# A change to a kernel

A Trainium2 kernel in Tile. Each change is traced through the code before it is run; then its result is given, and at the end why.

## The inputs

From the reference program:

~~~python
D_MODEL = 2048
BATCH = 1
SEQ = 256
DEPTH = 2
N_MIXERS = 2
N_ATTN_LAYERS = (DEPTH + N_MIXERS - 1) // N_MIXERS
N_RNN_LAYERS = DEPTH // N_MIXERS
GRID_W = 64
ROPE_THETA = 10000.0
HEAD_DIM = 128
N_Q_HEADS = D_MODEL // HEAD_DIM
N_KV_HEADS = 4
GQA_GROUP = N_Q_HEADS // N_KV_HEADS
Q_BLOCK = 128
ROPE_AXIS_DIM = HEAD_DIM // 2
ROPE_FREQS = ROPE_AXIS_DIM // 2
QKV_DIM = (N_Q_HEADS + 2 * N_KV_HEADS) * HEAD_DIM
D_RNN = D_MODEL
RNN_BLOCK_W = 256
RNN_BLOCKS = D_RNN // RNN_BLOCK_W
CONV_W = 4
CONV_LEFT = 2
CONV_RIGHT = CONV_W - 1 - CONV_LEFT
LRU_C = 8.0
D_FF = -(-8 * D_MODEL // (3 * 256)) * 256
EPS = 1e-6
kernel_name = "hybrid_axial_gqa_rglru_encoder"
_drawn_inputs = setup_inputs
def setup_inputs(seed: int = 0) -> dict:
    key = jax.random.key(seed)
    ks = jax.random.split(key, 24)
    f32 = jnp.float32
    def nrm(k, shape, fan_in):
        return jax.random.normal(k, shape, f32) * (fan_in ** -0.5)
    def small(k, shape, scale=0.01):
        return jax.random.normal(k, shape, f32) * scale
    u = jax.random.uniform(ks[15], (N_RNN_LAYERS, 2, D_RNN), f32, minval=0.9, maxval=0.999)
    s_lam = u ** (1.0 / LRU_C)
    rnn_lambda = jnp.log(s_lam) - jnp.log1p(-s_lam)
    return {
        "x": jax.random.normal(ks[0], (BATCH, SEQ, D_MODEL), f32),
        "norm_mix": 1.0 + small(ks[1], (DEPTH, D_MODEL), 0.02),
        "norm_ffn": 1.0 + small(ks[2], (DEPTH, D_MODEL), 0.02),
        "attn_w_qkv": nrm(ks[3], (N_ATTN_LAYERS, D_MODEL, QKV_DIM), D_MODEL),
        "attn_q_gain": 1.0 + small(ks[4], (N_ATTN_LAYERS, HEAD_DIM), 0.02),
        "attn_k_gain": 1.0 + small(ks[5], (N_ATTN_LAYERS, HEAD_DIM), 0.02),
        "attn_w_o": nrm(ks[6], (N_ATTN_LAYERS, N_Q_HEADS * HEAD_DIM, D_MODEL), N_Q_HEADS * HEAD_DIM),
        "rnn_w_in": nrm(ks[7], (N_RNN_LAYERS, D_MODEL, 2 * D_RNN), D_MODEL),
        "rnn_conv_w": nrm(ks[8], (N_RNN_LAYERS, CONV_W, D_RNN), CONV_W),
        "rnn_conv_b": small(ks[9], (N_RNN_LAYERS, D_RNN)),
        "rnn_w_a": nrm(ks[10], (N_RNN_LAYERS, 2, RNN_BLOCKS, RNN_BLOCK_W, RNN_BLOCK_W), RNN_BLOCK_W),
        "rnn_b_a": small(ks[11], (N_RNN_LAYERS, 2, D_RNN)),
        "rnn_w_i": nrm(ks[12], (N_RNN_LAYERS, 2, RNN_BLOCKS, RNN_BLOCK_W, RNN_BLOCK_W), RNN_BLOCK_W),
        "rnn_b_i": small(ks[13], (N_RNN_LAYERS, 2, D_RNN)),
        "rnn_lambda": rnn_lambda,
        "rnn_w_out": nrm(ks[14], (N_RNN_LAYERS, D_RNN, D_MODEL), D_RNN),
        "ffn_w_gate": nrm(ks[16], (DEPTH, D_MODEL, D_FF), D_MODEL),
        "ffn_w_up": nrm(ks[17], (DEPTH, D_MODEL, D_FF), D_MODEL),
        "ffn_w_down": nrm(ks[18], (DEPTH, D_FF, D_MODEL), D_FF),
    }
def setup_inputs(seed=0):
    import zlib
    import numpy as np
    out = dict(_drawn_inputs(seed))
    spreads = {}
    factors = {'norm_mix': 3.765,
     'norm_ffn': 2.669,
     'attn_q_gain': 8.0,
     'attn_k_gain': 8.0,
     'rnn_b_a': 44.938,
     'rnn_b_i': 32.626,
     'rnn_conv_b': 3.228}
    for name, (base, spread) in spreads.items():
        noise = np.random.default_rng([zlib.crc32(name.encode()), seed]).standard_normal(out[name].shape)
        drawn = base * np.exp(spread * noise) if base else spread * noise
        out[name] = __import__('jax').numpy.asarray(drawn.astype(out[name].dtype))
    for name, factor in factors.items():
        out[name] = (out[name] * factor).astype(out[name].dtype)
    return out
~~~

## The kernel

This version passes the check below.

~~~python
from contextlib import ExitStack
from functools import partial
import numpy as np
import concourse.bacc as bacc
import concourse.bass as bass
import concourse.tile as tile
from concourse import mybir
from concourse._compat import with_exitstack
from concourse.bass_utils import run_bass_kernel_spmd
F32 = mybir.dt.float32
F32R = mybir.dt.float32r
AF = mybir.ActivationFunctionType
ALU = mybir.AluOpType
AX = mybir.AxisListType
P = 128
S = 256
D = 2048
KT = D // P
NQ = 16
NKV = 4
GROUP = NQ // NKV
NBLK = 8
DFF = 5632
PARTS = [16, 14, 14]
HALF = 8
CHUNK = HALF * P
WIDE = 512
NW = D // WIDE
COMMON = {"nsq", "ssq", "nm", "nr", "rsq_s"}
EPS = 1e-6
LRU_C = 8.0
GRID_W = 64
WARM = 11
FIRST = 26
ONES = 12
NORM = 9
TURN = 8
SPREAD = 22
ROTATE = (6, 10, 14, 18)
KEYS = (42, 45, 48, 51)
VALUE = 30
USUAL = (17, 22, 17, 8, 9)
LATE = ((10, 23, 15, 13, 9), (5, 15, 17, 9, 5))
GATE_BUFS = 4
WHEN = (18, 25, 32, 39, 42, 46, 50, 54, 58, 60, 62, 64, 66, 70, 74)
WHEN_LAST = (5, 9, 13, 17, 19, 20, 21, 24, 24, 25, 26, 27, 33, 39, 39)
PK = {}
_o = 0
for _n, _w in (
    ("norm_mix", 32), ("gains", 2), ("norm_ffn", 32), ("conv_w", 64), ("conv_b", 16),
    ("b_a", 32), ("b_i", 32), ("lam", 32),
):
    PK[_n] = _o
    _o += _w
PKW = _o
PK0 = 34
AXES = [64 * a + 32 * h + f for h in range(2) for a in range(2) for f in range(32)]
@with_exitstack
def trunk(ctx, tc, w, out):
    nc = tc.nc
    act, dve, pool, pe, sync = nc.scalar, nc.vector, nc.gpsimd, nc.tensor, nc.sync
    cst = ctx.enter_context(tc.tile_pool(name="cst", bufs=1))
    wp = ctx.enter_context(tc.tile_pool(name="wp", bufs=3))
    xp = ctx.enter_context(tc.tile_pool(name="xp", bufs=16))
    tp = ctx.enter_context(tc.tile_pool(name="tp", bufs=2))
    scope = [tp]
    ps_a = ctx.enter_context(tc.tile_pool(name="ps_a", bufs=4, space=bass.MemoryType.PSUM))
    ps_m = ctx.enter_context(tc.tile_pool(name="ps_m", bufs=4, space=bass.MemoryType.PSUM))
    uid = [0]
    def nm(s):
        uid[0] += 1
        return f"{s}_{uid[0]}"
    def tmp(tag, shape=(P, S), dt=F32, bufs=2):
        pl = tp if tag in COMMON else scope[-1]
        return pl.tile(list(shape), dt, tag=tag, name=nm(tag), bufs=bufs)
    newest = {}
    def follow(i, j):
        tc.add_manual_dep(
            i.ins, j.ins.name,
            mybir.DependencyInfo(mybir.DependencyClass.NoSync, mybir.DependencyReason.DATA),
            reason="order",
        )
    def load_half(src, pieces=1, then=None):
        raw = wp.tile([P, CHUNK], F32, tag="raw", name=nm("raw"), bufs=5)
        hi = wp.tile([P, CHUNK], F32R, tag="hi", name=nm("hi"), bufs=5)
        lo = wp.tile([P, CHUNK], F32R, tag="lo", name=nm("lo"), bufs=5)
        newest["load"] = sync.dma_start(out=raw.rearrange("p (a b) -> p a b", a=src.shape[1]), in_=src)
        for i in range(pieces):
            sl = slice(i * CHUNK // pieces, (i + 1) * CHUNK // pieces)
            if i == pieces - 1 and then:
                then()
            newest["cast"] = act.copy(hi[:, sl], raw[:, sl])
            dve.tensor_tensor(lo[:, sl], raw[:, sl], hi[:, sl].bitcast(F32), ALU.subtract)
        return hi, lo
    def halves(src):
        return [src[:, a : a + HALF, :] for a in range(0, KT, HALF)]
    def pairs(src):
        return [src[c] for c in range(src.shape[0])]
    def out_order(src):
        groups = [pairs(src[g]) for g in range(NW)]
        return groups[0][:-1] + groups[1][:-1] + groups[0][-1:] + groups[1][-1:] + sum(groups[2:], [])
    def ffn_order(l):
        at = np.cumsum([0] + PARTS) // 2
        units = [pairs(w[f"w_gu{l}"][i]) for i in range(at[-1])]
        seq = units[: at[1]]
        for p in range(len(PARTS)):
            more = units[at[p + 1] : at[p + 2]] if p + 1 < len(PARTS) else []
            seq += more[:1] + [pairs(w[f"w_down{l}_{p}"][g]) for g in range(NW)] + more[1:]
        return sum(seq, [])
    order = [w["w_k"][i] for i in range(2 * KT // 4)]
    order += sum((halves(w["w_qv"][h % 20]) for h in range(NQ, NQ + 20)), [])
    order += out_order(w["w_o"]) + ffn_order(0)
    for b in range(-1, NBLK):
        xin = range(2 * b + 2, 2 * b + 4) if b + 1 < NBLK else []
        yin = range(KT + 2 * b, KT + 2 * b + 2) if b >= 0 else []
        both = [halves(w["w_in"][c]) for c in (*xin, *yin)]
        order += sum(zip(*both), ()) if b < 0 else sum(both, [])
    order += out_order(w["w_out"]) + ffn_order(1)
    taken = [0]
    def half():
        n = taken[0]
        taken[0] += 1
        if n == 0:
            return load_half(order[n], 2, partial(load_x, 0, 4))
        if n < KT // 2 and n % 2 == 0:
            load_x(2 * n, 4)
        if n == KT // 2 - 2:
            load_tables()
        got = load_half(order[n])
        if n == KT // 2 + 1:
            follow(sync.dma_start(out=x_tm, in_=w["xt"]), newest["load"])
        if n in (KT // 2 + 2, KT // 2 + 3):
            token_squares(n - KT // 2 - 2)
        return got
    def narrow():
        hi, lo = half()
        return [(hi[:, i * P : (i + 1) * P], lo[:, i * P : (i + 1) * P]) for i in range(HALF)]
    clock = [0]
    waiting = []
    def later(delay, fn):
        waiting.append((clock[0] + delay, fn))
    def step():
        clock[0] += 1
        due = [i for i, (t, _) in enumerate(waiting) if t <= clock[0]]
        if due:
            waiting.pop(due[0])[1]()
    def flush():
        while waiting:
            waiting.pop(0)[1]()
    def new_acc():
        return ps_a.tile([P, 2 * S], F32, tag="acc", name=nm("acc"))
    TURNED = ((0, 0), (0, 1), (1, 1), (1, 0))
    def blocks(acc, wt, xs, k0, total=KT):
        for i in range(0, len(wt), 2):
            last = k0 + i + 2 == total
            for n, (j, part) in enumerate(TURNED):
                k, w, stop = k0 + i + j, wt[i + j][part], last and n == 3
                if part:
                    pe.matmul(acc[:, S:], w, xs[k][:, :S], start=False, stop=stop)
                else:
                    pe.matmul(acc, w, xs[k], start=(k == 0), stop=stop)
                if n % 2:
                    step()
    def project(xs):
        acc = new_acc()
        for k0 in range(0, len(xs), HALF):
            blocks(acc, narrow(), xs, k0, len(xs))
        return acc
    def three(o, hi, lo, x, start, stop):
        pe.matmul(o, hi, x[:, :S], start=start, stop=False)
        pe.matmul(o, hi, x[:, S:], start=False, stop=False)
        pe.matmul(o, lo, x[:, :S], start=False, stop=stop)
    def project_sums(xs, n):
        banks = [new_acc() for _ in range(n)]
        for k0 in range(0, KT, HALF):
            for bank in banks:
                for k, (hi, lo) in enumerate(narrow(), k0):
                    three(bank[:, :S], hi, lo, xs[k], k == 0, k == KT - 1)
                    step()
        return [(bank[:, :S], bank[:, S:]) for bank in banks]
    def wide(accs, xs, k0, total):
        hi, lo = half()
        for j in range(CHUNK // WIDE):
            k = k0 + j
            wh, wl = (t[:, j * WIDE : (j + 1) * WIDE] for t in (hi, lo))
            for a in range(2):
                xh, xl = xs[k][:, a * P : (a + 1) * P], xs[k][:, S + a * P : S + (a + 1) * P]
                pe.matmul(accs[a], xh, wh, start=k == 0, stop=False)
                pe.matmul(accs[a], xl, wh, start=False, stop=False)
                step()
                pe.matmul(accs[a], xh, wl, start=False, stop=k == total - 1)
                step()
    def wide_project(xs, total):
        accs = [new_acc() for _ in range(2)]
        for k0 in range(0, total, 2):
            wide(accs, xs, k0, total)
        return accs
    def add_residual(g, accs, norm):
        for a in range(2):
            o = x_tm[:, a, g * WIDE : (g + 1) * WIDE]
            dve.tensor_tensor(o, o, accs[a], ALU.add)
        if norm is not None:
            norm.add(g)
    def output(xs, ready, norm, close):
        front = [[new_acc() for _ in range(2)] for _ in range(2)]
        for accs in front:
            for k0 in range(0, ready, 2):
                wide(accs, xs, k0, KT)
        flush()
        close()
        for g in range(NW):
            if g < 2:
                wide(front[g], xs, ready, KT)
            add_residual(g, front[g] if g < 2 else wide_project(xs, KT), norm)
        norm.finish()
    def evac(acc, tag):
        t = tmp(tag, bufs=4)
        act.copy(t, acc[:, S:])
        dve.tensor_tensor(t, acc[:, :S], t, ALU.add)
        return t
    def split(dst, src):
        dve.tensor_copy(dst[:, :S], src)
        dve.tensor_tensor(dst[:, S:], src, dst[:, :S].bitcast(F32), ALU.subtract)
    x_tm = cst.tile([P, 2, D], F32, tag="x", name="x")
    ident = cst.tile([P, P], F32, tag="ident", name="ident")
    pk = cst.tile([P, PKW], F32, tag="pk", name="pk")
    at = ctx.enter_context(ExitStack())
    ap = at.enter_context(tc.tile_pool(name="ap", bufs=2))
    scope.append(ap)
    xq = [ap.tile([P, 4, S], F32, tag=f"xq{k}", name=f"xq{k}", bufs=1) for k in range(KT // 4)]
    cn = ap.tile([P, 2 * S], F32, tag="cn", name="cn", bufs=1)
    ones = cst.tile([P, P], F32, tag="ones", name="ones")
    act.dma_start(out=pk[:, :PK0], in_=w["pk"][:, :PK0])
    pool.memset(ones, 1.0)
    idle = ps_m.tile([P, P], F32, tag="pm", name=nm("pm"))
    for i in range(WARM):
        pe.matmul(idle, ones, ones, start=True, stop=True)
    rope_c, rope_s = cn[:, :S], cn[:, S:]
    def col(name, i):
        o = PK[name] + i
        return pk[:, o : o + 1]
    class Norm:
        def __init__(self, gname, gofs):
            self.g = (gname, gofs)
            self.xs = []
            self.ss = tmp("ssq", (P, 2, NW))
        def scale(self, src):
            k = len(self.xs)
            g = col(self.g[0], self.g[1] + k)
            t = xp.tile([P, 2 * S], F32R, tag="xg", name=nm("xg"), bufs=16)
            act.activation(t[:, :S], src, AF.Copy, scale=g)
            dve.scalar_tensor_tensor(t[:, S:], src, g, t[:, :S].bitcast(F32), ALU.mult, ALU.subtract)
            self.xs.append(t)
        def square(self, g, a):
            sq = tmp("nsq", (P, WIDE))
            o = x_tm[:, a, g * WIDE : (g + 1) * WIDE]
            return act.activation(sq, o, AF.Square, accum_out=self.ss[:, a, g : g + 1])
        def add(self, g):
            later(TURN, partial(self.turn, g))
            for a in range(2):
                self.square(g, a)
        def turn(self, g):
            for i in range(2):
                pst = ps_m.tile([P, 2, S], F32, tag="pm", name=nm("pm"))
                for j in range(2):
                    c = g * WIDE + (2 * i + j) * P
                    for a in range(2):
                        pe.transpose(pst[:, j, a * P : (a + 1) * P], x_tm[:, a, c : c + P], ident)
                for j in range(2):
                    self.scale(pst[:, j, :])
        def mean(self):
            ms = tmp("nm", (P, 2))
            dve.tensor_reduce(ms, self.ss, AX.X, ALU.add)
            return ms
        def finish(self):
            ms = self.mean()
            dve.tensor_scalar(ms, ms, 1.0 / D, EPS, ALU.mult, ALU.add)
            self.r = rsqrt(ms, "nr")
        def spread(self):
            dg, pst = tmp("dg", bufs=1), ps_m.tile([P, 2 * S], F32, tag="pm", name=nm("pm"))
            for a in range(2):
                sl = slice(a * P, a * P + P)
                dve.tensor_scalar(dg[:, sl], ident, self.r[:, a : a + 1], None, ALU.mult)
                pe.matmul(pst[:, sl], ones, dg[:, sl], start=True, stop=True)
            self.row = tmp("row", bufs=1)
            act.copy(self.row, pst[:, :S])
    def rsqrt(v, tag):
        shape = v.shape
        r = tmp(tag, shape)
        t = tmp("rsq_t" if shape[1] == S else "rsq_s", shape)
        table_act(t, v, AF.Ln)
        table_act(r, t, AF.Exp, scale=-0.5)
        dve.tensor_tensor(t, v, r, ALU.mult)
        dve.scalar_tensor_tensor(t, t, -0.5, r, ALU.mult, ALU.mult)
        dve.scalar_tensor_tensor(r, t, 1.5, r, ALU.add, ALU.mult)
        return r
    prev = [None]
    def table_op(i):
        if prev[0] is not None:
            follow(i, prev[0])
        prev[0] = i
    def table_act(*a, **k):
        table_op(act.activation(*a, **k))
    def ln_exp_tables():
        table_op(act.preload_act_table_set("natural_log_exp_and_others"))
    ln_exp_tables()
    n0 = Norm("norm_mix", 0)
    def load_x(k0, n):
        a = k0 % 4
        sync.dma_start(out=xq[k0 // 4][:, a : a + n, :], in_=w["x"][:, k0 : k0 + n, :])
        for k in range(n):
            n0.scale(xq[k0 // 4][:, a + k, :])
    eb = ap.tile([P, S], F32, tag="eb", name="eb", bufs=1)
    ebt = ap.tile([P, 2], F32, tag="ebt", name="ebt", bufs=1)
    gq = ap.tile([P, 1], F32, tag="gq", name="gq", bufs=1)
    rope = []
    r_t = []
    def token_squares(g):
        for i in range(NW):
            follow(n0.square(2 * g + i // 2, i % 2), newest["cast"])
    def load_tables():
        sync.dma_start(out=cn, in_=w["cn"][:, : 2 * S])
        sync.dma_start(out=ident, in_=w["cn"][:, 2 * S :])
        dve.tensor_scalar(gq, col("gains", 0), float(P) ** -0.5, None, ALU.mult)
        tabs = [ap.tile([P, S], F32, tag=f"rope{k}", name=f"rope{k}", bufs=1) for k in range(2)]
        for t, src in zip(tabs, (rope_c, rope_s)):
            act.activation(t, src, AF.Copy, scale=gq)
        for src in (rope_c, rope_s):
            act.activation(src, src, AF.Copy, scale=col("gains", 1))
        rope.extend([tabs, (rope_c, rope_s)])
    def first_rms():
        ms = n0.mean()
        dve.tensor_scalar(ebt, ms, EPS / D, EPS * EPS, ALU.mult, ALU.add)
        dg = eb
        for a in range(2):
            dve.tensor_scalar(dg[:, a * P : (a + 1) * P], ident, ebt[:, a : a + 1], None, ALU.mult)
        dve.tensor_scalar(ms, ms, 1.0 / D, EPS, ALU.mult, ALU.add)
        r_t.append(rsqrt(ms, "rt0"))
        keys_values()
        def over_tokens():
            pst = ps_m.tile([P, 2 * S], F32, tag="pm", name=nm("pm"))
            for a in range(2):
                sl = slice(a * P, a * P + P)
                pe.matmul(pst[:, sl], ones, dg[:, sl], start=True, stop=True)
            act.copy(eb, pst[:, :S])
        later(ONES, over_tokens)
    k_acc = [new_acc() for _ in range(NKV)]
    for i in range(2 * KT // 4):
        wt = narrow()
        for j in range(2):
            blocks(k_acc[2 * (i % 2) + j], wt[4 * j : 4 * j + 4], n0.xs, 4 * (i // 2))
    later(FIRST, first_rms)
    def rope_sum(y, tabs, dst, eng=pool):
        c, s = tabs
        b = tmp("hb")
        for i in range(2):
            j = 1 - i
            eng.tensor_tensor(b[64 * j : 64 * j + 64], y[64 * i : 64 * i + 64], s[64 * i : 64 * i + 64], ALU.mult)
        eng.tensor_tensor(dst, y, c, ALU.mult)
        eng.tensor_tensor(dst, dst, b, ALU.add)
    def key(h, acc):
        y = evac(acc, "hy")
        sq = tmp("hsq" if h < 2 else "hq")
        pair = tmp("pr", (P, 2, S)) if h % 2 == 0 else None
        kf.extend([pair[:, i, :] for i in range(2)] if pair is not None else [])
        def rotate():
            act.activation(sq, y, AF.Square)
            rope_sum(y, rope[1], kf[h], dve)
        def stage():
            pst = ps_m.tile([P, 2 * S], F32, tag="pm", name=nm("pm"))
            pe.matmul(pst[:, :S], ones, sq, start=True, stop=True)
            v = tmp("fg")
            dve.scalar_tensor_tensor(v, pst[:, :S], 1.0 / P, eb, ALU.mult, ALU.add)
            dve.tensor_tensor(kf[h], kf[h], rsqrt(v, "fu"), ALU.mult)
            split(kT[h], kf[h])
        later(ROTATE[h], rotate)
        later(KEYS[h], stage)
    kf = []
    kT, vt = [], []
    def keys_values():
        kv = [ap.tile([P, 2, 2 * S], F32R, tag=f"xq{k}", name=f"kv{k}", bufs=1) for k in range(KT // 4)]
        kT.extend(kv[h // 2][:, h % 2, :] for h in range(NKV))
        vt.extend(kv[2 + h // 2][:, h % 2, :].rearrange("p (a b d) -> p a b d", a=2, b=2) for h in range(NKV))
    for h in range(NKV):
        key(h, k_acc[h])
    def value(h, acc):
        t = evac(acc, "hy")
        def stage():
            pst = ps_m.tile([P, 2 * S], F32, tag="pm", name=nm("pm"))
            for a in range(2):
                pe.transpose(pst[:, a * P : (a + 1) * P], t[:, a * P : (a + 1) * P], ident)
            for a in range(2):
                src, r = pst[:, a * P : (a + 1) * P], r_t[0][:, a : a + 1]
                act.activation(vt[h][:, 0, a, :], src, AF.Copy, scale=r)
                dve.scalar_tensor_tensor(vt[h][:, 1, a, :], src, r, vt[h][:, 0, a, :].bitcast(F32), ALU.mult, ALU.subtract)
        later(VALUE, stage)
    for h in range(NKV):
        value(h, project(n0.xs))
    sync.dma_start(out=pk[:, PK0:], in_=w["pk"][:, PK0:])
    def attend(h, acc, dst):
        late = h >= NQ - 1
        eng = dve if late else pool
        d_sum, d_sc, d_turn, d_val, d_split = LATE[h - NQ] if h >= NQ - 2 else USUAL
        g = h // GROUP
        y = evac(acc, "hy")
        q = tmp("hq")
        rope_sum(y, rope[0], q, eng)
        qs = tmp("qs", (P, 2 * S), F32R)
        ms = tmp("ms", (P, 2))
        def sums():
            yt = ps_m.tile([P, 2, P], F32, tag="pm", name=nm("pm"))
            for a in range(2):
                pe.transpose(yt[:, a, :], y[:, a * P : (a + 1) * P], ident)
            for a in range(2):
                act.activation(yt[:, a, :], yt[:, a, :], AF.Square, accum_out=ms[:, a : a + 1])
        def scores():
            sc = ps_m.tile([P, 2, S], F32, tag="pm", name=nm("pm"))
            for a in range(2):
                three(sc[:, a, :], qs[:, a * P : (a + 1) * P], qs[:, S + a * P : S + (a + 1) * P], kT[g], True, True)
            v = tmp("hv2", (P, 2))
            dve.scalar_tensor_tensor(v, ms, 1.0 / P, ebt, ALU.mult, ALU.add)
            f = rsqrt(v, "hf2")
            mx = tmp("mx", (P, 2))
            dve.tensor_reduce(mx, sc, AX.X, ALU.max, negate=True)
            dve.tensor_tensor(mx, mx, f, ALU.mult)
            pr = tmp("pr", (P, 2, S))
            sm = tmp("sm", (P, 2))
            for a in range(2):
                o = slice(a, a + 1)
                table_act(pr[:, a, :], sc[:, a, :], AF.Exp, bias=mx[:, o], scale=f[:, o], accum_out=sm[:, o])
            rs = tmp("rs", (P, 2))
            dve.reciprocal(rs, sm)
            for a in range(2):
                eng.tensor_scalar(pr[:, a, :], pr[:, a, :], rs[:, a : a + 1], 1.0, ALU.mult, ALU.mult)
            def turn():
                pt = ps_m.tile([P, 2, S], F32, tag="pm", name=nm("pm"))
                for b in range(2):
                    for a in range(2):
                        pe.transpose(pt[:, b, a * P : (a + 1) * P], pr[:, a, b * P : (b + 1) * P], ident)
                pT = tmp("pT", (P, 2, 2 * S), F32R)
                act.copy(pT[:, :, :S], pt)
                dve.tensor_tensor(pT[:, :, S:], pt, pT[:, :, :S].bitcast(F32), ALU.subtract)
                def values():
                    po = ps_m.tile([P, 2 * S], F32, tag="pm", name=nm("pm"))
                    for b in range(2):
                        three(po[:, :S], vt[g][:, 0, b, :], vt[g][:, 1, b, :], pT[:, b, :], b == 0, b == 1)
                    split(dst, po[:, :S])
                later(d_val, values)
            later(d_turn, turn)
        later(d_split, partial(split, qs, q))
        later(d_sum, sums)
        later(d_sc, scores)
    def act_pair():
        return xp.tile([P, 2, 2 * S], F32R, tag="act", name=nm("act"), bufs=9)
    def act_tiles(n):
        return [t[:, i, :] for t in [act_pair() for _ in range(n // 2)] for i in range(2)]
    o_t = act_tiles(NQ)
    for h in range(NQ):
        attend(h, project(n0.xs), o_t[h])
    cs = cst.tile([P, 32], F32, tag="cs", name="cs")
    ncs = cst.tile([P, 32], F32, tag="ncs", name="ncs")
    def decay_constants():
        lam = pk[:, PK["lam"] : PK["lam"] + 32]
        e, s, s2, q = (tmp(f"lr{i}", (P, 32), bufs=1) for i in range(4))
        dve.tensor_scalar(s, lam, -1.0, None, ALU.mult)
        dve.tensor_tensor(e, lam, s, ALU.max)
        table_act(e, e, AF.Exp, scale=-1.0)
        dve.tensor_scalar(s2, e, 2.0, None, ALU.add)
        dve.reciprocal(s2, s2)
        dve.tensor_tensor(e, e, s2, ALU.mult)
        dve.tensor_tensor(s2, e, e, ALU.mult)
        dve.tensor_scalar(q, s2, 2.0 / 15.0, 2.0 / 13.0, ALU.mult, ALU.add)
        for d in (11, 9, 7, 5, 3, 1):
            dve.tensor_tensor(q, q, s2, ALU.mult)
            dve.tensor_scalar(q, q, 2.0 / d, None, ALU.add)
        dve.tensor_tensor(q, q, e, ALU.mult)
        dve.scalar_tensor_tensor(q, s, 0.0, q, ALU.max, ALU.add)
        dve.tensor_scalar(cs, q, LRU_C, None, ALU.mult)
        dve.tensor_scalar(ncs, q, -LRU_C, None, ALU.mult)
    def end_attention():
        decay_constants()
        at.close()
        scope.pop()
    nf = Norm("norm_ffn", 0)
    output(o_t, KT - 2, nf, end_attention)
    def ffn(norm, nxt):
        ft = ExitStack()
        scope.append(ft.enter_context(tc.tile_pool(name="fp", bufs=2)))
        def unit():
            accs = wide_project(norm.xs, KT)
            h, t = tmp("fh", (P, 2, S)), act_pair()
            for a in range(2):
                r = norm.r[:, a : a + 1]
                sg = tmp("fs")
                table_act(sg, accs[a][:, :S], AF.Silu, scale=r)
                dve.scalar_tensor_tensor(h[:, a, :], accs[a][:, S:], r, sg, ALU.mult, ALU.mult)
            turned, ht = tmp("ft", (P, 2, S)), tmp("ht", (P, 2, S))
            dve.transpose(turned, h)
            for i in range(4):
                of = turned[32 * i : 32 * i + 32].rearrange("p a (k j c) -> p k a j c", k=2, j=4)
                for j in range(4):
                    to = ht[32 * j : 32 * j + 32].rearrange("p k (a i c) -> p k a i c", a=2, i=4)
                    act.copy(to[:, :, :, i, :], of[:, :, :, j, :])
            act.copy(t[:, :, :S], ht)
            dve.tensor_tensor(t[:, :, S:], ht, t[:, :, :S].bitcast(F32), ALU.subtract)
            return [t[:, 0, :], t[:, 1, :]]
        hid = sum((unit() for _ in range(PARTS[0] // 2)), [])
        for p in range(len(PARTS)):
            last = p == len(PARTS) - 1
            cur = hid
            hid = [] if last else unit()
            for g in range(NW):
                add_residual(g, wide_project(cur, PARTS[p]), nxt if last else None)
                if last and nxt is None:
                    sl = slice(g * WIDE, (g + 1) * WIDE)
                    for a in range(2):
                        sync.dma_start(out=out[:, a, sl], in_=x_tm[:, a, sl])
            if not last:
                hid += sum((unit() for _ in range(PARTS[p + 1] // 2 - 1)), [])
        if nxt is not None:
            nxt.finish()
        scope.pop()
        ft.close()
    nr = Norm("norm_mix", KT)
    ffn(nf, nr)
    rt = ctx.enter_context(ExitStack())
    scope.append(rt.enter_context(tc.tile_pool(name="rp", bufs=2)))
    later(SPREAD, nr.spread)
    def conv_branch(ct, bank):
        acc, run = bank
        b = tmp("cb", (P, S + 4))
        pool.memset(b[:, 0:2], 0.0)
        pool.memset(b[:, S + 2 : S + 4], 0.0)
        dve.tensor_tensor(b[:, 2 : S + 2], acc, nr.row, ALU.mult)
        xc = tmp("xc", bufs=4)
        act.activation(run, b[:, 0:S], AF.Identity, bias=col("conv_b", ct), scale=col("conv_w", ct))
        for k in range(1, 4):
            o = xc if k == 3 else run
            dve.scalar_tensor_tensor(o, b[:, k : k + S], col("conv_w", KT * k + ct), run, ALU.mult, ALU.add)
        xs = tmp("xs", (P, 2 * S), F32R, bufs=4)
        split(xs, xc)
        return xc, xs
    def gelu_branch(ct):
        acc, y = project_sums(nr.xs, 1)[0]
        if ct >= KT - 2:
            y = tmp("gl")
        dve.tensor_tensor(y, acc, nr.row, ALU.mult)
        return y
    gate_w = {}
    def load_gates(n):
        if n >= 4 * NBLK:
            return
        b, g = divmod(n, 4)
        lo = tmp("glo", (P, 4, P), F32R, bufs=GATE_BUFS)
        hi = tmp("ghi", (P, 4, P), F32R, bufs=GATE_BUFS)
        raw = tmp("graw", (P, 4, P), bufs=2)
        sync.dma_start(out=raw, in_=w["w_gates"][b, :, 4 * g : 4 * g + 4, :])
        act.copy(hi, raw)
        pool.tensor_tensor(lo, raw, hi[:].bitcast(F32), ALU.subtract)
        gate_w[n] = hi, lo
    class Block:
        def __init__(self, b):
            self.b = b
            self.eng = pool if b < NBLK - 1 else dve
            self.xcs, self.ys = [], []
            self.gate, self.th, self.hs = {}, {}, {}
        def gelu(self):
            for y in self.ys:
                table_act(y, y, AF.Gelu_apprx_tanh)
        def gates(self, g):
            b = self.b
            hi, lo = gate_w.pop(4 * b + g)
            pst = ps_m.tile([P, 2 * S], F32, tag="pm", name=nm("pm"))
            for j in range(2):
                o = pst[:, j * S : (j + 1) * S]
                for k in range(2):
                    m = 2 * k + j
                    x = self.xcs[k][1]
                    three(o, hi[:, m, :], lo[:, m, :], x, k == 0, k == 1)
            load_gates(4 * b + g + GATE_BUFS)
            for j in range(2):
                bias = col("b_a" if g < 2 else "b_i", (g % 2) * KT + 2 * b + j)
                sg = tmp(f"sg{g}")
                table_act(sg, pst[:, j * S : (j + 1) * S], AF.Sigmoid, bias=bias)
                if g >= 2:
                    pool.tensor_tensor(sg, sg, self.xcs[j][0], ALU.mult)
                else:
                    self.th[g, j] = pst[:, j * S : (j + 1) * S]
                    c = g * KT + 2 * b + j
                    table_act(self.th[g, j], sg, AF.Tanh, scale=cs[:, c : c + 1])
                self.gate[g, j] = sg
        def decay(self, d, j):
            a, th, c = self.gate[d, j], self.th[d, j], d * KT + 2 * self.b + j
            table_act(a, a, AF.Exp, scale=ncs[:, c : c + 1])
            q = tmp("sq", bufs=4)
            act.activation(q, a, AF.Square)
            dve.scalar_tensor_tensor(th, q, 1.0, th, ALU.add, ALU.mult)
        def scan(self, d, j):
            a, th = self.gate[d, j], self.th[d, j]
            table_act(th, th, AF.Sqrt)
            dve.tensor_tensor(th, th, self.gate[2 + d, j], ALU.mult)
            h = tmp("h", bufs=4)
            if d == 0:
                dve.tensor_tensor_scan(h, a, th, 0.0, ALU.mult, ALU.add)
            else:
                dve.tensor_tensor_scan(h[:, ::-1], a[:, ::-1], th[:, ::-1], 0.0, ALU.mult, ALU.add)
                self.eng.tensor_tensor(self.hs[j], self.hs[j], h, ALU.add)
            self.hs.setdefault(j, h)
        def finish(self, j):
            y = self.ys[j]
            dve.tensor_tensor(y, self.hs[j], y, ALU.mult)
            split(g_t[2 * self.b + j], y)
    g_t = act_tiles(KT)
    units = [(d, j) for j in range(2) for d in range(2)]
    blk = nxt = None
    for b in range(-1, NBLK):
        blk, nxt = nxt, Block(b + 1) if b + 1 < NBLK else None
        if blk:
            work = [partial(blk.gates, g) for g in range(4)]
            work += [partial(blk.decay, *u) for u in units]
            work += [partial(blk.scan, *u) for u in units]
            work += [blk.gelu] + [partial(blk.finish, j) for j in range(2)]
            when = WHEN if nxt else WHEN_LAST
            for t, fn in zip(when, work):
                later(t, fn)
        if nxt:
            banks = [] if blk else project_sums(nr.xs, 2)
            nxt.xcs = [
                conv_branch(2 * b + 2 + i, banks[i] if banks else project_sums(nr.xs, 1)[0]) for i in range(2)
            ]
            if not blk:
                for g in range(GATE_BUFS):
                    load_gates(g)
        if blk:
            blk.ys = [gelu_branch(2 * b + i) for i in range(2)]
    def end_recurrence():
        rt.close()
        scope.pop()
    nf = Norm("norm_ffn", KT)
    output(g_t, KT - 2, nf, end_recurrence)
    ffn(nf, None)
def _tiles(a):
    k, n = a.shape
    return np.ascontiguousarray(a.reshape(k // P, P, n // P, P).transpose(2, 1, 0, 3))
def _wide(a):
    k, n = a.shape
    return np.ascontiguousarray(a.reshape(k // (2 * P), 2, P, n // WIDE, WIDE).transpose(3, 0, 2, 1, 4))
def _feat(a):
    return a.reshape(-1, P).T
def _consts():
    f = np.float32
    nf = P // 4
    freqs = f(10000.0) ** (-np.arange(nf, dtype=f) / f(nf))
    p = np.array(AXES)
    t = np.arange(S)
    axis, half, fr = p // 64, (p % 64) // 32, freqs[p % 32]
    pos = np.where(axis[:, None] == 0, (t // GRID_W)[None, :], (t % GRID_W)[None, :]).astype(f)
    ang = pos * fr[:, None]
    sgn = np.where(half == 0, f(1.0), f(-1.0))[:, None]
    eye = np.eye(P, dtype=f)
    return np.ascontiguousarray(np.concatenate([np.cos(ang), np.sin(ang) * sgn, eye], 1).astype(f))
def kernel(**inp):
    inp = {k: np.asarray(v) for k, v in inp.items()}
    pk = np.concatenate(
        [
            _feat(inp["norm_mix"]), np.stack([inp["attn_q_gain"][0], inp["attn_k_gain"][0]], 1)[AXES],
            _feat(inp["norm_ffn"]), _feat(inp["rnn_conv_w"][0]),
            _feat(inp["rnn_conv_b"][0]), _feat(inp["rnn_b_a"][0]), _feat(inp["rnn_b_i"][0]),
            _feat(inp["rnn_lambda"][0]),
        ],
        1,
    )
    w_qkv = inp["attn_w_qkv"][0]
    heads = np.arange((NQ + NKV) * P).reshape(-1, P)[:, AXES].reshape(-1)
    w_qk, w_v = w_qkv[:, heads], w_qkv[:, (NQ + NKV) * P :]
    w_k = w_qk[:, NQ * P :].reshape(4, 4, P, 2, 2, P).transpose(0, 3, 2, 4, 1, 5)
    w_k = np.ascontiguousarray(w_k).reshape(8, P, HALF, P)
    arr = {
        "x": np.ascontiguousarray(inp["x"][0].reshape(S, KT, P).transpose(2, 1, 0)),
        "xt": np.ascontiguousarray(inp["x"][0].reshape(2, P, D).transpose(1, 0, 2)),
        "pk": np.ascontiguousarray(pk),
        "cn": _consts(),
        "w_qv": _tiles(np.concatenate([w_qk[:, : NQ * P], w_v], 1)),
        "w_k": w_k,
        "w_o": _wide(inp["attn_w_o"][0]),
        "w_in": _tiles(inp["rnn_w_in"][0]),
        "w_out": _wide(inp["rnn_w_out"][0]),
    }
    gates = np.concatenate([inp["rnn_w_a"][0], inp["rnn_w_i"][0]], 0)
    gates = gates.reshape(4, NBLK, 2, P, 2, P).transpose(1, 3, 0, 2, 4, 5)
    arr["w_gates"] = np.ascontiguousarray(gates).reshape(NBLK, P, 16, P)
    for l in range(2):
        both = np.stack([inp[f"ffn_w_{m}"][l].reshape(D, -1, S) for m in ("gate", "up")], 2)
        arr[f"w_gu{l}"] = _wide(both.reshape(D, -1))
        r0 = 0
        for p, n in enumerate(PARTS):
            arr[f"w_down{l}_{p}"] = _wide(inp["ffn_w_down"][l][r0 * P : (r0 + n) * P])
            r0 += n
    nc = bacc.Bacc("TRN2", target_bir_lowering=False, num_devices=1)
    w = {n: nc.dram_tensor(f"in_{n}_dram", a.shape, F32, kind="ExternalInput").ap() for n, a in arr.items()}
    out = nc.dram_tensor("out_0_dram", (P, 2, D), F32, kind="ExternalOutput").ap()
    with tile.TileContext(nc, schedule_with_timeline_sim=True) as tc:
        with tc.manual_schedule(engines={mybir.EngineType.PE}):
            trunk(tc, w, out)
    r = run_bass_kernel_spmd(nc, [{f"in_{n}_dram": a for n, a in arr.items()}], core_ids=[0])
    got = np.asarray(r.results[0]["out_0_dram"])
    return np.ascontiguousarray(got.transpose(1, 0, 2)).reshape(1, S, D)
~~~

## The check

Each version is built for the chip and then run in the instruction-level simulator with its race detector on. The run must end, and the outputs must be finite and agree with the reference within bounds. A version can fail by a data race, a semaphore race, a deadlock, NaN or inf, wrong values, a read of memory that it has not written, or a refusal by the build. The simulator fills memory that was never written with NaN and refuses most reads of bytes that still belong to an earlier tile. Tile gives a tile its slot at its first write; tiles of one tag take their slots in the order in which the code first writes them, while other ready work may be reordered; a deadlock over slots is found when the kernel is built. The race detector takes semaphore waits and drains, with what follows from them, as order. Queue order serves between TensorE's matmuls and transposes, except in the row-tile case below; on another engine it does not order a compute instruction's write after an earlier compute instruction's read, whatever the distance. It also counts as data races, when nothing orders them, two engines on one PSUM bank and 32-partition quadrant, reads included; two matmuls from different row tiles of one tiling mode into one bank and quadrant; and two Pool instructions in which different Q7 cores both read or both write the same 16 partitions, the cores being counted from each operand's start partition. A wait on an engine's compute instruction covers its earlier compute instructions. Most reads of SBUF or PSUM bytes last written under another tensor's name are refused, padding included.

## Change 1, to the kernel above

~~~diff
--- before.py
+++ after.py
@@ -21,7 +21,9 @@
 GROUP = NQ // NKV
 NBLK = 8
 DFF = 5632
-PARTS = [16, 14, 14]
+PARTS = [16, 16, 12]
+UNIT = 4
+SEVEN = (0, 4)
 HALF = 8
 CHUNK = HALF * P
 WIDE = 512
@@ -35,6 +37,7 @@
 ONES = 12
 NORM = 9
 TURN = 8
+TURN_LAST = 84
 SPREAD = 22
 ROTATE = (6, 10, 14, 18)
 KEYS = (42, 45, 48, 51)
@@ -92,6 +95,28 @@
             newest["cast"] = act.copy(hi[:, sl], raw[:, sl])
             dve.tensor_tensor(lo[:, sl], raw[:, sl], hi[:, sl].bitcast(F32), ALU.subtract)
         return hi, lo
+    def load_seven(srcs):
+        raw, hi, lo = ([wp.tile([P, 2, WIDE], dt, tag=t, name=nm(t), bufs=5) for _ in range(2)]
+                       for t, dt in (("raw", F32), ("hi", F32R), ("lo", F32R)))
+        for r, src in zip(raw, srcs):
+            sync.dma_start(out=r, in_=src)
+        sums, hs, ls = (tmp(t, (P, 4, WIDE), dt, bufs=1) for t, dt in (("ws", F32), ("wsh", F32R), ("wsl", F32R)))
+        (b11, b21), (b12, b22) = ([r[:, j, :] for j in range(2)] for r in raw)
+        t1, t3, t2, t4 = (sums[:, i, :] for i in range(4))
+        act.copy(hi[0], raw[0])
+        dve.tensor_tensor(lo[0], raw[0], hi[0][:].bitcast(F32), ALU.subtract)
+        for o, x, y in ((t1, b11, b12), (t3, b12, b22), (t2, t1, b22), (t4, t2, b21)):
+            dve.tensor_tensor(o, x, y, ALU.add)
+        act.copy(hi[1][:, 1, :], b22)
+        dve.tensor_tensor(lo[1][:, 1, :], b22, hi[1][:, 1, :].bitcast(F32), ALU.subtract)
+        for i in range(2):
+            sl = slice(2 * i, 2 * i + 2)
+            act.copy(hs[:, sl, :], sums[:, sl, :])
+            dve.tensor_tensor(ls[:, sl, :], sums[:, sl, :], hs[:, sl, :].bitcast(F32), ALU.subtract)
+        got = {f"t{n}": (hs[:, i, :], ls[:, i, :]) for i, n in enumerate((1, 3, 2, 4))}
+        for n, i, j in (("b11", 0, 0), ("b21", 0, 1), ("b22", 1, 1)):
+            got[n] = hi[i][:, j, :], lo[i][:, j, :]
+        return got
     def halves(src):
         return [src[:, a : a + HALF, :] for a in range(0, KT, HALF)]
     def pairs(src):
@@ -100,8 +125,11 @@
         groups = [pairs(src[g]) for g in range(NW)]
         return groups[0][:-1] + groups[1][:-1] + groups[0][-1:] + groups[1][-1:] + sum(groups[2:], [])
     def ffn_order(l):
-        at = np.cumsum([0] + PARTS) // 2
-        units = [pairs(w[f"w_gu{l}"][i]) for i in range(at[-1])]
+        at = np.cumsum([0] + PARTS) // UNIT
+        units = []
+        for i in range(at[-1]):
+            both = [(w[f"w_gate{l}"][i, c], w[f"w_up{l}"][i, c]) for c in range(KT // 2)]
+            units.append(sum(([b] if c in SEVEN else list(b) for c, b in enumerate(both)), []))
         seq = units[: at[1]]
         for p in range(len(PARTS)):
             more = units[at[p + 1] : at[p + 2]] if p + 1 < len(PARTS) else []
@@ -126,7 +154,7 @@
             load_x(2 * n, 4)
         if n == KT // 2 - 2:
             load_tables()
-        got = load_half(order[n])
+        got = (load_seven if isinstance(order[n], tuple) else load_half)(order[n])
         if n == KT // 2 + 1:
             follow(sync.dma_start(out=x_tm, in_=w["xt"]), newest["load"])
         if n in (KT // 2 + 2, KT // 2 + 3):
@@ -178,18 +206,22 @@
                     three(bank[:, :S], hi, lo, xs[k], k == 0, k == KT - 1)
                     step()
         return [(bank[:, :S], bank[:, S:]) for bank in banks]
-    def wide(accs, xs, k0, total):
+    def block(xs, k, a):
+        return tuple(xs[k][:, s + a * P : s + (a + 1) * P] for s in (0, S))
+    def product(o, x, wt, start, stop):
+        (xh, xl), (wh, wl) = x, wt
+        pe.matmul(o, xh, wh, start=start, stop=False)
+        pe.matmul(o, xl, wh, start=False, stop=False)
+        step()
+        pe.matmul(o, xh, wl, start=False, stop=stop)
+        step()
+    def wide(accs, xs, k0, total, begun=False):
         hi, lo = half()
         for j in range(CHUNK // WIDE):
             k = k0 + j
             wh, wl = (t[:, j * WIDE : (j + 1) * WIDE] for t in (hi, lo))
             for a in range(2):
-                xh, xl = xs[k][:, a * P : (a + 1) * P], xs[k][:, S + a * P : S + (a + 1) * P]
-                pe.matmul(accs[a], xh, wh, start=k == 0, stop=False)
-                pe.matmul(accs[a], xl, wh, start=False, stop=False)
-                step()
-                pe.matmul(accs[a], xh, wl, start=False, stop=k == total - 1)
-                step()
+                product(accs[a], block(xs, k, a), (wh, wl), k == 0 and not begun, k == total - 1)
     def wide_project(xs, total):
         accs = [new_acc() for _ in range(2)]
         for k0 in range(0, total, 2):
@@ -244,6 +276,7 @@
             self.g = (gname, gofs)
             self.xs = []
             self.ss = tmp("ssq", (P, 2, NW))
+            self.forms = {}
         def scale(self, src):
             k = len(self.xs)
             g = col(self.g[0], self.g[1] + k)
@@ -252,11 +285,11 @@
             dve.scalar_tensor_tensor(t[:, S:], src, g, t[:, :S].bitcast(F32), ALU.mult, ALU.subtract)
             self.xs.append(t)
         def square(self, g, a):
-            sq = tmp("nsq", (P, WIDE))
+            sq = tmp("nsq", (P, WIDE), bufs=1)
             o = x_tm[:, a, g * WIDE : (g + 1) * WIDE]
             return act.activation(sq, o, AF.Square, accum_out=self.ss[:, a, g : g + 1])
         def add(self, g):
-            later(TURN, partial(self.turn, g))
+            later(TURN_LAST if self.g[0] == "norm_ffn" and g == NW - 1 else TURN, partial(self.turn, g))
             for a in range(2):
                 self.square(g, a)
         def turn(self, g):
@@ -268,6 +301,22 @@
                         pe.transpose(pst[:, j, a * P : (a + 1) * P], x_tm[:, a, c : c + P], ident)
                 for j in range(2):
                     self.scale(pst[:, j, :])
+                if self.g[0] == "norm_ffn" and 2 * g + i in SEVEN:
+                    self.form(2 * g + i, pst)
+        def form(self, c, src):
+            v, t = tmp("fv", (P, 2, S), bufs=1), tmp("fw", (P, 4, P), bufs=1)
+            for j in range(2):
+                act.activation(v[:, j, :], src[:, j, :], AF.Copy, scale=col(self.g[0], self.g[1] + 2 * c + j))
+            (a11, a21), (a12, a22) = ([v[:, j, a * P : (a + 1) * P] for a in range(2)] for j in range(2))
+            for i, x, y, op in (
+                (0, a21, a22, ALU.subtract), (1, a11, a21, ALU.subtract),
+                (2, t[:, 0, :], a11, ALU.subtract), (3, a12, t[:, 2, :], ALU.add),
+            ):
+                pool.tensor_tensor(t[:, i, :], x, y, op)
+            hi, lo = (tmp(f"f{n}", (P, 4, P), F32R, bufs=len(SEVEN)) for n in "hl")
+            act.copy(hi, t)
+            dve.tensor_tensor(lo, t, hi[:].bitcast(F32), ALU.subtract)
+            self.forms[c] = [(hi[:, i, :], lo[:, i, :]) for i in range(4)]
         def mean(self):
             ms = tmp("nm", (P, 2))
             dve.tensor_reduce(ms, self.ss, AX.X, ALU.add)
@@ -450,10 +499,10 @@
         later(d_split, partial(split, qs, q))
         later(d_sum, sums)
         later(d_sc, scores)
-    def act_pair():
-        return xp.tile([P, 2, 2 * S], F32R, tag="act", name=nm("act"), bufs=9)
+    def act_four():
+        return xp.tile([P, UNIT, 2 * S], F32R, tag="act", name=nm("act"), bufs=5)
     def act_tiles(n):
-        return [t[:, i, :] for t in [act_pair() for _ in range(n // 2)] for i in range(2)]
+        return [t[:, i, :] for t in [act_four() for _ in range(n // UNIT)] for i in range(UNIT)]
     o_t = act_tiles(NQ)
     for h in range(NQ):
         attend(h, project(n0.xs), o_t[h])
@@ -477,34 +526,62 @@
         dve.scalar_tensor_tensor(q, s, 0.0, q, ALU.max, ALU.add)
         dve.tensor_scalar(cs, q, LRU_C, None, ALU.mult)
         dve.tensor_scalar(ncs, q, -LRU_C, None, ALU.mult)
+    ft = []
+    def begin_ffn():
+        scope.pop()
+        ft.append(ExitStack())
+        scope.append(ft[0].enter_context(tc.tile_pool(name="fp", bufs=2)))
     def end_attention():
         decay_constants()
         at.close()
-        scope.pop()
+        begin_ffn()
     nf = Norm("norm_ffn", 0)
     output(o_t, KT - 2, nf, end_attention)
     def ffn(norm, nxt):
-        ft = ExitStack()
-        scope.append(ft.enter_context(tc.tile_pool(name="fp", bufs=2)))
+        def bank():
+            return ps_m.tile([P, 2 * S], F32, tag="pm", name=nm("pm"))
         def unit():
-            accs = wide_project(norm.xs, KT)
-            h, t = tmp("fh", (P, 2, S)), act_pair()
-            for a in range(2):
-                r = norm.r[:, a : a + 1]
-                sg = tmp("fs")
-                table_act(sg, accs[a][:, :S], AF.Silu, scale=r)
-                dve.scalar_tensor_tensor(h[:, a, :], accs[a][:, S:], r, sg, ALU.mult, ALU.mult)
-            turned, ht = tmp("ft", (P, 2, S)), tmp("ht", (P, 2, S))
+            xs, r = norm.xs, [norm.r[:, a : a + 1] for a in range(2)]
+            m1, p5, p7, p6 = (bank() for _ in range(4))
+            c11, c21, c12, c22 = (new_acc() for _ in range(4))
+            for c in range(KT // 2):
+                if c not in SEVEN:
+                    for accs in ((c11, c21), (c12, c22)):
+                        wide(accs, xs, 2 * c, KT, begun=accs[0] is c11 or c > 1)
+                    continue
+                wt, first, end = half(), c == SEVEN[0], c == SEVEN[-1]
+                n1, n3, n2, n4 = norm.forms[c]
+                a11, a12, a22 = block(xs, 2 * c, 0), block(xs, 2 * c + 1, 0), block(xs, 2 * c + 1, 1)
+                for o, x, y in ((m1, a11, "b11"), (p5, n1, "t1"), (p7, n3, "t3"), (p6, n2, "t2")):
+                    product(o, x, wt[y], first, end)
+                for o, x, y in ((c21, a22, "t4"), (c11, a12, "b21"), (c12, n4, "b22")):
+                    product(o, x, wt[y], first, False)
+                if end:
+                    base, v, u, x = (tmp(f"e{i}", (P, 2 * S), bufs=1) for i in range(4))
+                    act.copy(base, m1)
+                    dve.tensor_tensor(u, base, p6, ALU.add)
+                    dve.tensor_tensor(v, u, p5, ALU.subtract)
+                    dve.tensor_tensor(u, u, p7, ALU.add)
+                    dve.tensor_tensor(x, u, p5, ALU.subtract)
+            h = tmp("hid", (P, 2, 2 * S), bufs=1)
+            for o, y, b in ((base, base, c11), (u, u, c21)):
+                dve.tensor_tensor(o, y, b, ALU.add)
+            for a, (o, y, b) in enumerate(((base, v, c12), (u, x, c22))):
+                table_act(o, o, AF.Silu, scale=r[a])
+                dve.tensor_tensor(h[:, a, :], b, y, ALU.subtract)
+                dve.scalar_tensor_tensor(h[:, a, :], h[:, a, :], r[a], o, ALU.mult, ALU.mult)
+            turned, t = tmp("turned", (P, 2, 2 * S), bufs=1), act_four()
             dve.transpose(turned, h)
+            ht = h.rearrange("p a (b c) -> p (a b) c", c=S)
             for i in range(4):
-                of = turned[32 * i : 32 * i + 32].rearrange("p a (k j c) -> p k a j c", k=2, j=4)
+                of = turned[32 * i : 32 * i + 32].rearrange("p a (k j c) -> p k a j c", k=UNIT, j=4)
                 for j in range(4):
                     to = ht[32 * j : 32 * j + 32].rearrange("p k (a i c) -> p k a i c", a=2, i=4)
                     act.copy(to[:, :, :, i, :], of[:, :, :, j, :])
             act.copy(t[:, :, :S], ht)
             dve.tensor_tensor(t[:, :, S:], ht, t[:, :, :S].bitcast(F32), ALU.subtract)
-            return [t[:, 0, :], t[:, 1, :]]
-        hid = sum((unit() for _ in range(PARTS[0] // 2)), [])
+            return [t[:, k, :] for k in range(UNIT)]
+        hid = sum((unit() for _ in range(PARTS[0] // UNIT)), [])
         for p in range(len(PARTS)):
             last = p == len(PARTS) - 1
             cur = hid
@@ -516,11 +593,11 @@
                     for a in range(2):
                         sync.dma_start(out=out[:, a, sl], in_=x_tm[:, a, sl])
             if not last:
-                hid += sum((unit() for _ in range(PARTS[p + 1] // 2 - 1)), [])
+                hid += sum((unit() for _ in range(PARTS[p + 1] // UNIT - 1)), [])
         if nxt is not None:
             nxt.finish()
         scope.pop()
-        ft.close()
+        ft.pop().close()
     nr = Norm("norm_mix", KT)
     ffn(nf, nr)
     rt = ctx.enter_context(ExitStack())
@@ -635,7 +712,7 @@
             blk.ys = [gelu_branch(2 * b + i) for i in range(2)]
     def end_recurrence():
         rt.close()
-        scope.pop()
+        begin_ffn()
     nf = Norm("norm_ffn", KT)
     output(g_t, KT - 2, nf, end_recurrence)
     ffn(nf, None)
@@ -690,8 +767,8 @@
     gates = gates.reshape(4, NBLK, 2, P, 2, P).transpose(1, 3, 0, 2, 4, 5)
     arr["w_gates"] = np.ascontiguousarray(gates).reshape(NBLK, P, 16, P)
     for l in range(2):
-        both = np.stack([inp[f"ffn_w_{m}"][l].reshape(D, -1, S) for m in ("gate", "up")], 2)
-        arr[f"w_gu{l}"] = _wide(both.reshape(D, -1))
+        for m in ("gate", "up"):
+            arr[f"w_{m}{l}"] = _wide(inp[f"ffn_w_{m}"][l])
         r0 = 0
         for p, n in enumerate(PARTS):
             arr[f"w_down{l}_{p}"] = _wide(inp["ffn_w_down"][l][r0 * P : (r0 + n) * P])
~~~

### Trace

1. The diff, hunk by hunk.
- `PARTS = [16, 16, 12]`, `UNIT`, `SEVEN`: the FFN splits into 4 + 4 + 3 units of four hidden blocks.
- `TURN_LAST = 84`: a later delay for one transpose group.
- `load_seven`: two tiles each of tags raw, hi and lo, plus `ws`, `wsh`, `wsl` of [P, 4, 512].
- `ffn_order` and `half`: gate/up tuples for c = 0 and 4, separate halves otherwise.
- `block`, `product`, `wide(..., begun=False)`: the start flag becomes `k == 0 and not begun`.
- `Norm`: `forms`, `nsq` with one buffer, delayed last turn, new `form`.
- `act_four`: five slots of 8 KiB instead of nine of 4 KiB.
- `begin_ffn`: opens pool fp inside the `close` callback.
- `unit`: four `pm` banks, four `acc` banks, seven-product algebra, transposes through `turned` back into `h`.
- Host: `w_gate{l}` and `w_up{l}` replace `w_gu{l}`.

2. Counts. 5632 / 128 = 44 hidden blocks and 16 + 16 + 12 = 44. `_wide` gives the gate matrix 5632 / 512 = 11 groups by 8 chunks, and `at[-1]` = 44 // 4 = 11. The order per unit is one tuple for c = 0, gate and up for c = 1 to 3, a tuple for c = 4, then pairs. `unit` calls `half()` in the same sequence, since each `wide` takes one half, c11/c21 first (gate) and c12/c22 second (up). These agree.

3. Are all bytes of `load_seven` written before use? `hi[0]`, `lo[0]` are whole. Of `hi[1]`, `lo[1]` only index 1 is written, and `got` takes only (1, 1) for b22. `sums` is filled in the order t1, t3, t2, t4, with t2 reading t1 and t4 reading t2. Nothing unwritten is read.

4. Space, since it is tight. cst is about 18,656 B, wp 15 × 4096 = 61,440, xp 32,768 + 40,960 = 73,728, tp about 2,368: 156,192. fp adds fv 2048, fw 2048, fh and fl 8192, the ws group 24,576, e0 to e3 8192, hid 4096 and turned 4096: 53,248. The sum is 209,440. The recurrence pool is dg 1024, row 1024, cb 2080, xc 4096, xs 8192, gl 2048, glo and ghi 16,384, graw 4096, sg 8192, sq 4096, h 4096 = 55,328, in all 211,520. The Trainium skill's SBUF page gives 224 KiB less 16 KiB, about 208 KiB. Both fit.

5. Slots of `act`: `o_t` takes four. The first four units fill one free slot and then slots released by the output projection. At p = 0 `cur` holds four, `unit()` takes the fifth, and the other three come after the down projection has read `cur`. No cycle appears.

6. Does the delayed turn find its bank and data in time? In the first unit c = 0 costs 7 products of two steps, 14. c = 1 to 3 cost 16 each, reaching 62, and c = 4 reaches 76. Step 84 falls inside c = 5. The four `pm` banks m1, p5, p7, p6 have their evacuations written after c = 4, so a slot can be reclaimed. xs[12] is wanted at c = 6, after the turn. forms[0] and forms[4] come from g = 0 and g = 2, turned after `close()` opened fp.

7. Algebra. With b12 and b21 negated, a12 and a22 negated, Winograd's terms are S1 = a21 − a22 (n1), S2 = n1 − a11 (n2), S3 = a11 − a21 (n3), S4 = −(a12 + n2) = −n4; T1 = −t1, T3 = t3, T2 = t2, T4 = t4. Gate rows are m1 + a12·b21 and m1 + p6 + p7 + a22·t4, matching `base + c11` and `u + c21`. Up rows are n4·b22 − (u − p5), and minus (u + p7 − p5), matching c12 − v and c22 − x. At the seven-product chunks c22 needs no term of its own; it must therefore contain only the other six chunks.

8. Start flags, bank by bank, for one unit. At c = 0 `first` is true: m1, p5, p7, p6 each get `start=True`; then `for o, x, y in ((c21, a22, "t4"), (c11, a12, "b21"), (c12, n4, "b22")): product(o, x, wt[y], first, False)` starts c21, c11 and c12. c22 is not in either list.

9. So who starts c22? Its first matmul is in `wide((c12, c22), xs, 2, KT, begun=False)` at c = 1. There k = 2 and then 3, and the flag is `k == 0 and not begun`. With k = 2 the first factor is false, whatever `begun` says. A middle trip, c = 5, has k = 10 and 11: false. The last, c = 7, has k = 14 and 15: false, with stop at 15. Since 0 is in `SEVEN`, no `wide` call of a unit ever sees k = 0. c22 receives no start in any of the 11 units of either layer.

10. What does the unstarted write meet? c22 comes from `new_acc()`, tag "acc", four rotating banks. Before the first unit, the `output` accumulators wrote all 512 columns of these banks on 128 partitions with a start first. The skill's PSUM page says only a start clears the written bits (transposes of 1- or 2-byte elements apart), and a matmul without it adds where a bit is set. ScalarE and VectorE do not touch bits, and no memset of c22 is printed. The bits in c22's slot are therefore set by the earlier tile, and the matmul at k = 2 must read the old sum, which is another tile's data, and add to it.

11. How does that show? The check refuses a read of bytes that still belong to an earlier tile, and the simulator follows the written bits, so the accumulate at c22's first matmul is such a read. Were the accumulate not counted as a read and nothing else refused it, `h[:, 1, :] = c22 − x` would carry the previous sum into the hidden rows of the second token block, giving finite wrong values at the end.

12. Remaining places. DVE reads one PSUM operand per instruction: `u = base + p6`, `v = u − p5`, `c12 − v` all obey. `form` runs on Pool over SBUF only, on `fv` copied out of PSUM by ScalarE. `ht` reuses `h` after `dve.transpose(turned, h)`; its sixteen copies cover all four 32-partition groups, and Tile orders them after the transpose. Nothing earlier in the run fails.

13. Weighing. The missing start on c22 is certain on every schedule and first met in the first unit of the first FFN. The forecast is a refusal of the accumulate onto another tile's PSUM bytes, ahead of wrong values, which is what remains if the accumulation is not checked as a read and nothing else refuses it.

Verdict before the run: it reads memory that it has not written, or goes out of bounds (chance of passing: 4 in 100).

### Result

The version read memory that it had not written, or went out of bounds.

~~~text
RuntimeError: Attempt to read data for psum tensor acc_667_3173 (id: 120) accessed memory that's potentially conflicting with
  - acc_619_2970 (line 179, id: 110)
~~~

## Trying a fix

Steps 8 to 10 already found this fault: `c22` gets no start, because `k == 0 and not begun` is false at k = 2. The message's acc_667_3173 is read while its bank may still hold acc_619_2970, an earlier `acc` tile. The repair must start `c22` alone, at k = 2.

~~~diff
--- before.py
+++ after.py
@@ -216,5 +216,5 @@
         pe.matmul(o, xh, wl, start=False, stop=stop)
         step()
-    def wide(accs, xs, k0, total, begun=False):
+    def wide(accs, xs, k0, total, fresh=None):
         hi, lo = half()
         for j in range(CHUNK // WIDE):
@@ -222,5 +222,6 @@
             wh, wl = (t[:, j * WIDE : (j + 1) * WIDE] for t in (hi, lo))
             for a in range(2):
-                product(accs[a], block(xs, k, a), (wh, wl), k == 0 and not begun, k == total - 1)
+                start = k == 0 or (j == 0 and accs[a] is fresh)
+                product(accs[a], block(xs, k, a), (wh, wl), start, k == total - 1)
     def wide_project(xs, total):
         accs = [new_acc() for _ in range(2)]
@@ -548,5 +549,5 @@
                 if c not in SEVEN:
                     for accs in ((c11, c21), (c12, c22)):
-                        wide(accs, xs, 2 * c, KT, begun=accs[0] is c11 or c > 1)
+                        wide(accs, xs, 2 * c, KT, fresh=c22 if c == 1 else None)
                     continue
                 wt, first, end = half(), c == SEVEN[0], c == SEVEN[-1]
~~~

At c = 1 only `c22` matches `fresh`, and only at j = 0, so its first matmul overwrites all 512 columns. c11, c21 and c12 keep their sums from c = 0, and other callers still start at k = 0. No tile or byte is added. The seven-product algebra and the step counts agree on paper. What remains is a fault hidden behind the first, in the delayed turn, the four `pm` banks or the rounding of the sums. Chance of passing: 87 in 100.

The patched version passed the check.

The pass confirms the missing start: the patch changes the start flag of no bank but `c22`, and the refusal is gone. It cures the fault, adds no order and gives up no part of the change. The risks that the forecast named, the delayed turn, the four `pm` banks and the rounding, did not show in the simulator; the patched version was not run on a chip. The printed code shows no other place to mend.

## Why change 1 failed

The Trainium skill's PSUM page gives the rule: a matmul without a start adds where the written bit is set and overwrites where it is clear. Before the change `wide_project` sent every chunk through `wide`, so both banks met k = 0 there.

A chip is harmed too, by that page and with no error: the up half of token block 1 would carry an old sum (not run).

The trace in hindsight. The forecast was right, and steps 8 to 10 decided it. The signs of step 7 hold: Winograd's T1 = b12 − b11 with b12 negated gives −(b11 + b12) = −t1. Step 4 is off in small figures. With tiles padded to 32 B, the four small tags of tp take 64 B each, so tp is 2,304 B. A cb tile of 1,040 B takes 1,056, so the recurrence pool is 55,360 B. The two totals are then 209,376 and 211,488, still under about 208 KiB. The message settles the doubt left in step 11: the accumulate without a start counts as a read of the earlier tile's bytes. The pass of the patched version bears out, for the simulator, that the space of step 4 fits, that the slots of step 5 make no cycle and that the algebra of step 7 agrees with the reference.

To carry over. When a start flag is tied to k = 0 and a change sends chunk 0 down another path, list every accumulator and find the one matmul that starts it; a bank absent from the new path's product list, and not set to 0 by a memset, needs its start at its own first matmul.
